# A change to a kernel

A Trainium2 kernel in raw Bass. Each change is traced through the code before it is run; then its result is given, and at the end why.

## The inputs

From the reference program:

~~~python
D_MODEL = 1024
BATCH = 1
SEQ = 256
DEPTH = 1
HEAD_DIM = 64
DIL_GROUPS = ((128, 1), (512, 4), (2048, 16))
A_HEADS_PER_GROUP = 4
A_HEADS = A_HEADS_PER_GROUP * len(DIL_GROUPS)
A_OUT = A_HEADS_PER_GROUP * HEAD_DIM
B_HEADS = 4
B_V_DIM = 2 * HEAD_DIM
B_OUT = B_HEADS * B_V_DIM
C_HEADS = 4
C_OUT = C_HEADS * HEAD_DIM
IDX_HEADS = 8
IDX_DIM = 64
TOPK_MAX = 256
D_FF = 2816
NUM_BUCKETS = 32
MAX_DISTANCE = 2048
BIAS_HEADS = A_HEADS + B_HEADS + C_HEADS
Q_BLOCK = 128
RMS_EPS = 1e-6
A_QKV_COLS = 3 * A_HEADS * HEAD_DIM
B_QK_COLS = 4 * B_HEADS * HEAD_DIM
B_V_COLS = B_HEADS * B_V_DIM
C_COLS = C_HEADS * HEAD_DIM + 2 * HEAD_DIM
IDX_COLS = IDX_HEADS * IDX_DIM + IDX_DIM + IDX_HEADS
GATE_COLS = 3 * D_MODEL
N_IN = A_QKV_COLS + B_QK_COLS + B_V_COLS + C_COLS + IDX_COLS + GATE_COLS
CTX_LEN = 256
GRID_W = 64
HY_WIDTH = 512
HY_BANDS = 16
HY_EMB = 2 * HY_BANDS + 1
HY_FILTER_ORDER = 64
HY_DECAY_TARGET = 1e-2
HY_DECAY_SHORT = 0.3
HY_DECAY_LONG = 1.5
def setup_inputs(seed=0):
    out = dict(first_inputs(seed))
    for name, value in second_inputs(seed + 1).items():
        if name != "x":
            out[name + "_2"] = value
    return out
def setup_inputs(seed=0):
    import zlib
    import numpy as np
    out = dict(_drawn_inputs(seed))
    spreads = {}
    factors = {'diff_lambda': 3.464,
     'hy_conv_b_2': 3.187,
     'hy_ffn_b1_2': 4.201,
     'hy_ffn_b2_2': 2.736,
     'hy_freq_2': 7.518,
     'rw_ln_b_2': 7.163}
    for name, (base, spread) in spreads.items():
        noise = np.random.default_rng([zlib.crc32(name.encode()), seed]).standard_normal(out[name].shape)
        drawn = base * np.exp(spread * noise) if base else spread * noise
        out[name] = jnp.asarray(drawn.astype(out[name].dtype))
    for name, factor in factors.items():
        out[name] = (out[name] * factor).astype(out[name].dtype)
    return out
~~~

## The kernel

This version passes the check below. Parts that the changes do not touch are left out, as marked.

~~~python
import math
from contextlib import ExitStack
import concourse.bass as bass
import numpy as np
from concourse import mybir
P = 128
T = 256
TT = T // P
D = 1024
KC = D // P
D_FF = 2816
FC = D_FF // P
# ... lines 13 to 20 left out
EPS = 1e-6
# ... lines 22 to 28 left out
NE, CAP, D_EXP = 16, 32, 2048
# ... lines 30 to 34 left out
AX_X = mybir.AxisListType.X
# ... lines 36 to 41 left out
        self.src, self.first = [], {}
    def mark(self, name):
        self.first[name] = len(self.src)
# ... lines 45 to 68 left out
        self.nc, self.ctx, self.phase, self.made = nc, ctx, phase, {}
# ... lines 70 to 80 left out
        self.eng, self.sem, self.n = eng, sem, 0
# ... lines 82 to 93 left out
    st = g.stream
# ... lines 95 to 99 left out
        dst = g.ring[:, i % R, 0:n]
# ... lines 101 to 112 left out
def split_hi(nc, g, act, i):
    s, n = i, g.stream.src[i][0]
    wait_tile(g, act, i)
    if s >= H:
        act.wait_ge(g.split_used, s - H + 1)
    nc.scalar.copy(g.whi[:, s % H, 0:n], g.ring[:, i % R, 0:n]).then_inc(g.hi_done, 1)
def split_lo(nc, g, dve, i):
    s, n = i, g.stream.src[i][0]
    dve.wait_ge(g.hi_done, s + 1)
    nc.vector.tensor_tensor(g.wlo[:, s % H, 0:n], g.ring[:, i % R, 0:n], g.whi[:, s % H, 0:n].bitcast(F32),
                            ALU.subtract).then_inc(g.tiles_split, 1)
def split_pair(g, pe, i, k):
    s, n = i, g.stream.src[i][0]
    pe.wait_ge(g.tiles_split, s + 1)
    return [w[:, s % H, 0:n].rearrange("p (k n) -> p k n", k=k) for w in (g.whi, g.wlo)]
def wait_used(g, eng, i):
    eng.wait_ge(g.split_used, i + 1)
# ... lines 130 to 136 left out
def product3(nc, out, lhs, rhs, start, stop, shared=False):
    nc.tensor.matmul(out, lhs[0], rhs[0], start=start, stop=False, skip_group_check=shared)
    nc.tensor.matmul(out, lhs[0], rhs[1], start=False, stop=False, skip_group_check=shared)
    return nc.tensor.matmul(out, lhs[1], rhs[0], start=False, stop=stop, skip_group_check=shared)
def rms_transposed(g, nc, S, src, dst, gain, shift):
    xn, ss, ps = g.xn, g.ss, g.ps
# ... lines 143 to 149 left out
        nc.vector.tensor_scalar(ss[:, 2:4], ss[:, 0:2], 1.0 / D, EPS, ALU.mult, ALU.add).then_inc(S["mean"], 1)
# ... lines 151 to 153 left out
            nc.vector.tensor_scalar(xn[:, t], src[:, t], ss[:, 4 + t:5 + t], None, ALU.mult).then_inc(S["normed"], 1)
# ... lines 155 to 181 left out
        self.nc, self.g, self.S, self.src, self.xn, self.j = nc, g, S, src, xn, j
# ... lines 183 to 201 left out
        t, half = q // 2, q % 2
# ... lines 203 to 207 left out
        t, half = q // 2, q % 2
# ... lines 209 to 229 left out
        self.nc, self.g, self.S, self.src, self.gain, self.pair, self.first = nc, g, S, src, gain, pair, first
    def quarter(self, q, k):
        t, half = self.order[q]
        kk = 4 * half + k
# ... lines 234 to 236 left out
        for q, (t, half) in enumerate(self.order):
# ... lines 238 to 244 left out
        nc, g, S = self.nc, self.g, self.S
# ... lines 246 to 258 left out
        nc, g, S = self.nc, self.g, self.S
# ... lines 260 to 268 left out
        nc.vector.tensor_scalar(g.ss[:, 2:4], g.ss[:, 0:2], 1.0 / D, EPS, ALU.mult, ALU.add).then_inc(S["mean"], 1)
# ... lines 270 to 273 left out
        S = Sems(nc, ctx, "setup")
# ... lines 275 to 280 left out
        block = ctx.enter_context(nc.Block(no_gpsimd_drain=True))
# ... lines 282 to 307 left out
        def _(sp):
            load_tiles(g, sp, R)
            sp.dma_start(buckets[:, 0:BIAS_HEADS], I["rel_bias"]).then_inc(S["buckets"], 16)
            sp.dma_start(buckets[:, BIAS_HEADS:], I["k_onehot"]).then_inc(S["buckets"], 16)
            sp.dma_start(dmask[:], I["k_dmask"]).then_inc(S["buckets"], 16)
            sp.dma_start(lamv[:, 0:256], I["diff_lambda"].rearrange("l a b -> l (a b)").to_broadcast([P, 256])
                         ).then_inc(S["lam"], 16)
            sp.wait_ge(S["dbias"], 1)
            sp.dma_start(g.bias_dram, dbias[:]).then_inc(S["stored"], 16)
            sp.wait_ge(S["stored"], 16)
        @block.tensor
        def _(pe):
            pe.wait_ge(S["rows"], n_rows[0])
            nc.tensor.transpose(g.ps[:, 0, 0:NA], rows[0:NA, 0, :], g.ident[0:NA, 0:NA])
            nc.tensor.transpose(g.ps[:, 1, 0:NB], rows[0:NB, 1, :], g.ident[0:NB, 0:NB]).then_inc(S["cols"], 1)
            pe.wait_ge(S["buckets"], 48)
            nc.tensor.matmul(g.ps[0:BIAS_HEADS, 2, 0:DIST], buckets[:, 0:BIAS_HEADS], buckets[:, BIAS_HEADS:],
                             start=True, stop=True).then_inc(S["bias_ps"], 1)
# ... lines 326 to 345 left out
        S = Sems(nc, ctx, name)
        side = beside(S, ctx, name) if beside else None
        late = [ctx.enter_context(nc.sbuf_tensor(f"{name}_late_{part}", [P, LATE, T], F32R)) for part in ("hi", "lo")]
        early = [ctx.enter_context(nc.sbuf_tensor(f"{name}_hid_{part}", [P, FC - LATE, T], F32R)) for part in ("hi", "lo")]
        silu = ctx.enter_context(nc.sbuf_tensor(f"{name}_silu", [P, 2, 2 * T], F32))
        tmp = ctx.enter_context(nc.sbuf_tensor(f"{name}_tmp", [P, 2 * T], F32))
        split_buffers(nc, ctx, g, name)
        xt, ps = g.xt2, g.ps
        first = g.stream.first[name]
# ... lines 355 to 359 left out
        block = ctx.enter_context(nc.Block(no_gpsimd_drain=True))
# ... lines 361 to 368 left out
        def _(sp):
            if side:
                side.start_loads(sp)
                for k in range(2 * pairs):
                    load_tiles(g, sp, first + k + R + 1)
                    side.load(sp, k)
                side.load_context(sp)
            load_tiles(g, sp, down0 + pairs + R)
            if side:
                side.store(sp)
# ... lines 379 to 497 left out
        S = Sems(nc, ctx, "mix")
        def sb(name, shape):
            return ctx.enter_context(nc.sbuf_tensor(name, shape, F32))
        pr = sb("proj", [P, TT, N_IN])
        ps = g.ps
# ... lines 503 to 511 left out
            def _(sp):
                load_tiles(g, sp, in0 + n_in + R)
            @block.tensor
            def _(pe):
                entry.pe(pe)
                for k in range(n_in):
                    if k >= 4:
                        pe.wait_ge(S1["copied"], k - 3)
                    column_product(nc, g, pe, in0 + k, ps[:, k % 4, :], entry if k == 0 else None)
# ... lines 521 to 525 left out
            def _(act):
                entry.act(act)
                act.wait_ge(S1["rstd"], 1)
                def copy(k):
                    wait_used(g, act, in0 + k)
                    dst, src = copy_out(k)
                    for t in range(TT):
                        ins = nc.scalar.activation(dst[:, t], src[:, t], ACT.Copy, scale=g.ss[:, 6 + t:7 + t])
                    ins.then_inc(S1["copied"], 1)
                with_splits(lambda i: split_hi(nc, g, act, i) if i >= in0 + 2 else None, tiles, copy)
            @block.vector
            def _(dve):
                entry.dve(dve)
                for i in tiles[2:]:
                    split_lo(nc, g, dve, i)
# ... lines 541 to 544 left out
        S = Sems(nc, ctx, "att")
        def sb(name, shape):
            return ctx.enter_context(nc.sbuf_tensor(name, shape, F32))
        ps = g.ps
# ... lines 549 to 559 left out
            def _(sp):
                skew = bass.AP(tensor=g.bias_dram.tensor, offset=0, ap=[[1, P], [DIST, BIAS_HEADS], [1, T]])
                sp.dma_start(g.bias[:], skew).then_inc(S1["skewed"], 16)
                sp.dma_start(flip[:], g.I["k_flip"]).then_inc(S1["skewed"], 16)
# ... lines 564 to 594 left out
            def _(pool):
                pool.wait_ge(S1["inverse"], 1)
                for n in (1, 3, 5):
                    nc.gpsimd.tensor_tensor(*scaled(n), ALU.mult).then_inc(S1["unit1"], 1)
# ... lines 599 to 607 left out
                    nc.vector.tensor_reduce(hs[:, t, h0:h0 + heads], s3, AX_X, ALU.add).then_inc(S1["summed"], 1)
                dve.wait_ge(S1["summed"], len(parts))
                nc.vector.tensor_scalar(hs[:, :, 0:45], hs[:, :, 0:45], 1.0 / HD, EPS, ALU.mult, ALU.add).then_inc(S1["mean"], 1)
# ... lines 611 to 662 left out
        S = Sems(nc, ctx, "idx")
        def sb(name, shape):
            return ctx.enter_context(nc.sbuf_tensor(name, shape, F32))
        relu = sb("relu", [P, 2, 2, T])
        wix = sb("wix", [P, TT, IDX_HEADS])
        ps = g.ps
        block = ctx.enter_context(nc.Block(no_gpsimd_drain=True))
# ... lines 670 to 682 left out
        def _(act):
            for i, (t, m) in enumerate(pairs):
                nk = causal_keys(t)[0]
                act.wait_ge(S["raw"], i + 1)
                if i >= 2:
                    act.wait_ge(S["added"], 2 * (i - 1))
                b = 2 * (i % 2)
                nc.scalar.activation(relu[:, i % 2, :, 0:nk], ps[:, b:b + 2, 0:nk], ACT.Relu, scale=HD ** -0.5).then_inc(S["relu"], 1)
# ... lines 691 to 713 left out
        ch(nc.vector.match_replace(out=wk, in_to_replace=top[:], in_values=src, imm_value=-3e38))
# ... lines 715 to 731 left out
        S = Sems(nc, ctx, "sm")
        def sb(name, shape):
            return ctx.enter_context(nc.sbuf_tensor(name, shape, F32))
        lg = sb("logits", [P, 2, 4, T])
        pt = sb("probs_t", [P, 2, 8, P])
        st = sb("stats", [P, 2, 16])
        rden = sb("rden", [P, 4, 4])
        ps, o = g.ps, g.o
        top, cnt = sb("top", [P, 8]), sb("cnt", [P, 4])
        work, sel = pr[:, 0, T:2 * T], pr[:, 0, 2 * T:5 * T].rearrange("p (k n) -> p k n", k=3)
        steps = [(u, h0 + h, t) for u in "ab" for h0 in (0, 2) for t in range(TT) for h in range(2)] + [("c", 0, t) for t in range(TT)]
        block = ctx.enter_context(nc.Block(no_gpsimd_drain=True))
# ... lines 744 to 925 left out
def column_product(nc, g, pe, i, bank, entry=None):
# ... lines 927 to 942 left out
def turn_rows(nc, g, pe, S, src, dst_name, n, bank0=0):
    q = 0
    for t in range(TT):
        for half in range(n // 4):
# ... lines 947 to 953 left out
def turned_place(g, dst, q, n, bank0=0):
    t, half = q // (n // 4), q % (n // 4)
    return (dst[:, 4 * half:4 * half + 4, P * t:P * t + P],
            g.ps[:, bank0 + q % 2, :].rearrange("p (k n) -> p k n", k=4))
def turned_hi(nc, g, act, S, pair, dst_name, n, bank0=0):
    for q in range(TT * n // 4):
        act.wait_ge(S[dst_name + "_turned"], q + 1)
        nc.scalar.copy(*turned_place(g, pair[0], q, n, bank0)).then_inc(S[dst_name + "_hi"], 1)
def turned_lo(nc, g, dve, S, pair, dst_name, n, bank0=0):
    for q in range(TT * n // 4):
        dve.wait_ge(S[dst_name + "_hi"], q + 1)
        lo, src = turned_place(g, pair[1], q, n, bank0)
        hi = turned_place(g, pair[0], q, n, bank0)[0]
        nc.vector.tensor_tensor(lo, src, hi.bitcast(F32), ALU.subtract).then_inc(S[dst_name], 1)
def mixer_out(nc, g, pr):
    with ExitStack() as ctx:
        S = Sems(nc, ctx, "mo")
        def sb(name, shape):
            return ctx.enter_context(nc.sbuf_tensor(name, shape, F32))
        ps, o = g.ps, g.o
        split_buffers(nc, ctx, g, "mixout")
        y, tmp, sq = pr[:, :, 0:D], pr[:, :, D:2 * D], pr[:, :, 2 * D:2 * D + 512]
        st = sb("st", [P, TT, 8])
        dnorm = col(g, "diff_out_norm")
        br0 = g.stream.first["w_branch_a"]
        out0 = g.stream.first["w_out"]
        a, c, b0, b1 = range(br0, br0 + 4)
        block = ctx.enter_context(nc.Block(no_gpsimd_drain=True))
# ... lines 982 to 991 left out
        def summed(bank, t):
            return ps[:, bank + 2 * t:bank + 2 * t + 2, :].rearrange("p b n -> p (b n)")
        @block.sync
        def _(sp):
            load_tiles(g, sp, out0 + 4 + R)
        @block.scalar
        def _(act):
            def hi_o(q):
                act.wait_ge(S["ot_turned"], q + 1)
                dst, from_ = turned_o(0, q)
# ... lines 1002 to 1005 left out
            def gates(branch):
# ... lines 1007 to 1036 left out
        def _(pool):
            for t in range(TT):
                pool.wait_ge(S["gated"], 3 + t)
                nc.gpsimd.tensor_tensor(y[:, t], y[:, t], tmp[:, t], ALU.add).then_inc(S["y_ac"], 1)
        @block.vector
        def _(dve):
            ch = Chain(dve, S["dve"])
            v = nc.vector
            def lo_o(q):
                dve.wait_ge(S["ot_hi"], q + 1)
                dst, from_ = turned_o(1, q)
                hi = turned_o(0, q)[0].bitcast(F32)
# ... lines 1049 to 1059 left out
            def lo_y(q):
                dve.wait_ge(S["yt_hi"], q + 1)
                dst, from_ = turned_y(1, q)
                v.tensor_tensor(dst, from_, turned_y(0, q)[0].bitcast(F32), ALU.subtract).then_inc(S["yt"], 1)
# ... lines 1064 to 1068 left out
            v.tensor_scalar(st[:, :, 0:4], st[:, :, 0:4], 1.0 / P, EPS, ALU.mult, ALU.add).then_inc(S["mean"], 1)
# ... lines 1070 to 1081 left out
            for t in range(TT):
                gate("c", t, tmp[:, t], 0).then_inc(S["gated"], 1)
            split_lo(nc, g, dve, b1)
            def add_b(t):
                dve.wait_ge(S["y_ac"], t + 1)
                ch(gate("b", t, tmp[:, t], 4))
                v.tensor_tensor(y[:, t], y[:, t], tmp[:, t], ALU.add).then_inc(S["y"], 1)
# ... lines 1089 to 1098 left out
            for t in range(TT):
                if t:
                    wait_used(g, dve, out0 + 3)
# ... lines 1102 to 1106 left out
        def _(pe):
            def turn(src, t, chunks, bank, turned):
                for n, k in enumerate(chunks):
                    mm = nc.tensor.transpose(ps[:, bank, P * n:P * n + P], src[:, t, P * k:P * k + P], g.ident[:])
                mm.then_inc(S[turned], 1)
# ... lines 1112 to 1122 left out
            part(a, 1, 0, 4, True, True).then_inc(g.split_used, 1)
# ... lines 1124 to 1128 left out
            part(c, 1, 6, 0, True, True).then_inc(g.split_used, 1)
# ... lines 1130 to 1133 left out
            part(b0, 1, 2, 4, True, False).then_inc(g.split_used, 1)
# ... lines 1135 to 1137 left out
            part(b1, 1, 4, 4, False, True).then_inc(g.split_used, 1)
# ... lines 1139 to 1141 left out
            for half in range(2):
                turn(y, 1, range(4 * half, 4 * half + 4), 2 + half, "yt_turned")
            part(out0 + 1, 0, 2, 4, False, False)
            pe.wait_ge(S["yt"], 3)
            part(out0, 1, 0, 4, True, False).then_inc(g.split_used, 1)
            part(out0 + 1, 1, 2, 4, False, False).then_inc(g.split_used, 1)
            pe.wait_ge(S["yt"], 4)
            part(out0 + 2, 0, 4, 4, False, False)
            part(out0 + 3, 0, 6, 4, False, True).then_inc(S["first_summed"], 1)
            part(out0 + 2, 1, 4, 4, False, False).then_inc(g.split_used, 1)
            part(out0 + 3, 1, 6, 4, False, True).then_inc(g.split_used, 1)
def token_product(nc, g, pe, lhs, i0, n_tiles, k0=0):
    for m in range(n_tiles):
        w = split_pair(g, pe, i0 + m, 2)
        for c in range(2):
            k = 2 * m + c
            for t in range(TT):
                for n in range(2):
# ... lines 1160 to 1165 stand in the diff
    g.ps = ctx.enter_context(nc.psum_tensor("ps", [P, 8, 512], F32))
    g.ring = sb("ring", [P, R, WT])
    g.ident, g.va, g.vb = sb("ident", [P, P]), sb("va", [P, NA]), sb("vb", [P, NB])
    g.ones = sb("ones", [P, T])
    g.lam, g.ss = sb("lam", [P, 1]), sb("ss", [P, 8])
    g.x, g.xquarter = sb("x", [P, TT, D]), sb("xquarter", [P, 4, P])
    g.xt2 = [ctx.enter_context(nc.sbuf_tensor(f"xt_{part}", [P, KC, T], F32R)) for part in ("hi", "lo")]
    g.tile_loaded = [ctx.enter_context(nc.semaphore(f"tile_loaded_{i}")) for i in range(R)]
    g.hi_done, g.tiles_split, g.split_used = (
        ctx.enter_context(nc.semaphore(n)) for n in ("hi_done", "tiles_split", "split_used"))
# ... lines 1176 to 1190 left out
def first_block(nc, g, I, ctx, dump=None):
    with ExitStack() as mine:
        def sb(name, shape):
            return mine.enter_context(nc.sbuf_tensor(name, shape, F32))
        g.o, g.bias = sb("o", [P, TT, D]), sb("bias", [P, BIAS_HEADS, T])
        g.xn = g.o
# ... lines 1197 to 1204 left out
def constants():
    ident = np.eye(P, dtype=np.float32)
# ... lines 1207 to 1224 left out
CH = 32
NCH = T // CH
PAIRS = 4
# ... lines 1228 to 1231 left out
TPE = 3 * KC
ER = 16
EXPERTS_PER_TURN = 2
# ... lines 1235 to 1249 left out
class Modulation:
    steps = {k: 2 if k in (2, 5, 8, 11, 14) else 1 for k in range(2, 21)}
    TAPS, NORM, LAST, SPEC = 6, 12, 13, 14
    def __init__(self, nc, g, I, S, ctx, name):
        def sb(nm, shape, scope=ctx):
            return scope.enter_context(nc.sbuf_tensor(f"{name}_{nm}", shape, F32))
        self.nc, self.g, self.I, self.S, self.ps = nc, g, I, S, g.ps
# ... lines 1257 to 1262 left out
        self.csil, self.rows, self.sel = sb("csil", [P, KC, 32]), sb("mod_rows", [P, 2, 256]), sb("mod_sel", [P, 2])
        self.post, self.slot = sb("post", [P, 2, KC]), sb("mod_tile", [P, WT])
        self.post_rows = sb("post_rows", [2 * KC, P])
        self.cx = self.slot[:].rearrange("p (t n) -> p t n", t=TT)
        self.normed = Normed(nc, g, S, self.cx, g.xn, 1)
# ... lines 1268 to 1275 left out
        I, S = self.I, self.S
        sp.dma_start(self.sel[:], I["k_modsel"]).then_inc(S["sel"], 16)
        for dst, src in ((self.feat[:], I["k_feat"]), (self.w1[:], I["hy_ffn_w1_2"][0]), (self.w2[:], I["hy_ffn_w2_2"][0]),
                         (self.w3[:], I["hy_ffn_w3_2"][0])):
            sp.dma_start(dst, src).then_inc(S["ffn_in"], 16)
        for dst, src in ((self.fz[:], I["k_fz"].rearrange("(t p) n -> p t n", p=P)),
                         (self.decay[:], I["k_decay"].rearrange("(t p) n -> p t n", p=P))):
# ... lines 1283 to 1298 left out
        S = self.S
# ... lines 1300 to 1303 left out
        S, ps, mm_, fz = self.S, self.ps, self.nc.tensor.matmul, self.fz
# ... lines 1305 to 1395 left out
        S, nc, g = self.S, self.nc, self.g
# ... lines 1397 to 1400 left out
        S, nc = self.S, self.nc
# ... lines 1402 to 1421 left out
        S, tt = self.S, self.nc.gpsimd.tensor_tensor
        ch = Chain(pool, S["pool"])
# ... lines 1424 to 1431 left out
        S, g, ps, v, arg, k2 = self.S, self.g, self.ps, self.nc.vector, self.arg, self.k2
# ... lines 1433 to 1466 left out
        S, g, v = self.S, self.g, self.nc.vector
# ... lines 1468 to 1473 left out
            v.tensor_tensor(self.post[:, j], m3[:, KC * m:KC * m + KC, 0], col(g, name, 0, KC), ALU.mult).then_inc(S["post"], 1)
# ... lines 1475 to 1481 left out
def feature_product(g, nc, pe, S, i0, n_chunks, x, banks=4, after={}):
# ... lines 1483 to 1502 left out
def mix_neighbours(v, ch, dst, src, own, prev, nxt, add=None):
# ... lines 1504 to 1514 left out
    def __init__(self, nc, g, I, S, sb, keys, banks, squares=None):
        self.nc, self.g, self.I, self.S, self.keys, self.banks = nc, g, I, S, keys, banks
# ... lines 1517 to 1554 left out
        kk = self.g.kk[:].rearrange("p c t -> p (c t)")
# ... lines 1556 to 1559 left out
        S = Sems(nc, ctx, "ctx")
        def sb(name, shape):
            return ctx.enter_context(nc.sbuf_tensor(name, shape, F32))
        raw = sb("ctx_raw", [P, 9, T])
        normed = Normed(nc, g, S, g.x, g.xn, 0)
# ... lines 1565 to 1570 left out
        def _(sp):
            units.load(sp)
            load_tiles(g, sp, i0 + 5)
            load_lora(g, sp, I, 0)
            load_tiles(g, sp, i0 + 5 + R)
        @block.tensor
        def _(pe):
            feature_product(g, nc, pe, S, i0, 9, g.xt2, after={7: units.pe_sums, 8: units.pe_back})
        @block.gpsimd
        def _(pool):
            normed.pool(pool)
            pool.wait_ge(S["keys_mixed"], PAIRS)
            units.pool(pool)
# ... lines 1584 to 1628 left out
        def sb(name, shape):
            return ctx.enter_context(nc.sbuf_tensor("pj_" + name, shape, F32))
# ... lines 1631 to 1642 left out
        def _(sp):
            for dst, src in ((fz[:], I["k_fz"].rearrange("(t p) n -> p t n", p=P)), (gi[:], I["k_gi"].rearrange("(k p) n -> p k n", p=P)),
                             (alt[:], I["k_alt"])):
                sp.dma_start(dst, src).then_inc(S["consts"], 16)
            units.load(sp)
            load_lora(g, sp, I, 0)
            load_tiles(g, sp, i0 + nf // 2 + R)
# ... lines 1650 to 1652 left out
            def turn(pe):
                pe.wait_ge(S["z"], 1)
                for t in range(TT):
                    for c in range(4):
                        mm = nc.tensor.transpose(ps[:, 4 + t, P * c:P * c + P], zh[:, 4 + c, P * t:P * t + P], g.ident[:])
                mm.then_inc(S["zturn"], 1)
# ... lines 1659 to 1686 left out
        def _(pool):
            pool.wait_ge(S["mixed"], 8)
            nc.gpsimd.tensor_tensor(zh[:, 4:8], zh[:, 4:8], zh[:, 8:12], ALU.mult).then_inc(S["z"], 1)
            pool.wait_ge(S["mixed"], 16)
            units.pool(pool)
# ... lines 1692 to 1764 left out
        def sb(n, shape):
            return ctx.enter_context(nc.sbuf_tensor(f"{name}_{n}", shape, F32))
# ... lines 1767 to 1780 left out
        def sb(nm, shape):
            return ctx.enter_context(nc.sbuf_tensor(f"{name}i_{nm}", shape, F32))
# ... lines 1783 to 1801 left out
            def _(sp):
                sp.wait_ge(S["lora"], 1)
                load_lora(g, sp, I, 1)
# ... lines 1805 to 1919 left out
        def sb(nm, shape):
            return ctx.enter_context(nc.sbuf_tensor(f"{name}c_{nm}", shape, F32))
# ... lines 1922 to 2168 left out
class States:
# ... lines 2170 to 2174 left out
    def pe_step(self, pe, n):
# ... lines 2176 to 2178 left out
        if n < self.moves:
            for par in range(2):
                lo = HD * par
# ... lines 2182 to 2194 left out
        for pr in range(PAIRS):
            for par in range(2):
                lo = HD * par
# ... lines 2198 to 2223 left out
def recurrence_states(nc, g, store, part, st, ctx_only, name, d):
    with ExitStack() as ctx:
        S = Sems(nc, ctx, name + "s")
        states = States(nc, g, S, store, part, st, ctx_only, d)
        normed = Normed(nc, g, S, g.x, g.xn, 0) if ctx_only else None
        block = ctx.enter_context(nc.Block(no_gpsimd_drain=True))
        @block.tensor
        def _(pe):
            for n in range(NCH):
                states.pe_step(pe, n)
                if normed and n < 4:
                    normed.pe(pe, n)
        if normed:
            @block.scalar
            def _(act):
                for q in range(4):
                    normed.act_hi(act, q)
# ... lines 2241 to 2251 left out
def merge_phase(nc, g, I, z, yh, store):
    with ExitStack() as ctx:
        S = Sems(nc, ctx, "mg")
        def sb(name, shape):
            return ctx.enter_context(nc.sbuf_tensor("mg_" + name, shape, F32))
        gates, post = sb("gates", [P, TT, 2 * D]), sb("post", [P, D])
        lng, lnb, gup = sb("lng", [P, RW_WIDTH]), sb("lnb", [P, RW_WIDTH]), sb("gup", [P, RW_WIDTH])
        hsel = sb("hsel", [P, 2])
        slg, q = sb("slg", [P, T]), sb("q", [P, PAIRS, T])
# ... lines 2261 to 2263 left out
        mixed, tmp = sb("mixed", [P, TT, D]), sb("tmp", [P, TT, D])
        ss = sb("ss", [P, 8])
        y, vt = store["y"], store["v"]
        ps, v = g.ps, nc.vector
        i0, hy0, rw0, out0 = (g.stream.first[n] for n in ("w_gates", "hy_proj", "rw_proj", "w_out_2"))
# ... lines 2269 to 2271 left out
        def branch_rows(part, t):
            return (g.xt2[part][:, PAIRS:2 * PAIRS, P * t:P * t + P], ps[:, 1 + t, :].rearrange("p (c n) -> p c n", c=PAIRS))
        @block.sync
        def _(sp):
            for dst, src in ((lng[:], I["rw_ln_g_2"].to_broadcast([P, RW_WIDTH])), (lnb[:], I["rw_ln_b_2"].to_broadcast([P, RW_WIDTH])),
# ... lines 2277 to 2285 stand in the diff
                column_product(nc, g, pe, i0 + i, ps[:, i % 2, :])
            pe.wait_ge(S["consts"], 80)
            pe.wait_ge(S["slg"], 1)
            pe.wait_ge(S["q"], 1)
            pe.wait_ge(S["gates"], 8)
            for t in range(TT):
                mm_(ps[:, 2 + t, :], slg[:, P * t:P * t + P], gup[:], start=True, stop=True)
# ... lines 2293 to 2296 left out
            token_product(nc, g, pe, g.xt2, hy0, 2)
            pe.wait_ge(S["yrw"], 1)
            for t in range(TT):
                for c in range(PAIRS):
# ... lines 2301 to 2321 stand in the diff
                if k >= 2:
                    gate(k - 2)
            nc.scalar.copy(g.xt2[0][:, 0:4], yh[:]).then_inc(S["yh_hi"], 1)
            for i in (hy0 + 2, hy0 + 3, hy0 + 4):
                split_hi(nc, g, act, i)
# ... lines 2327 to 2342 stand in the diff
            for i in range(3):
                split_lo(nc, g, dve, i0 + i)
            for c in range(PAIRS):
                ch(v.scalar_tensor_tensor(q[:, c], z[:, c], col(g, "rw_r_k_2", c), store["kmod"][:, c], ALU.mult, ALU.mult))
            v.memset(ss[:, 6:8], 0.0).then_inc(S["q"], 1)
            ch(v.tensor_reduce(st[:, :, 0], heads(y), AX_X, ALU.add))
            ch(v.tensor_scalar(st[:, :, 0], st[:, :, 0], 1.0 / HD, None, ALU.mult))
            for t in range(TT):
                m3 = st[:, t, 0].unsqueeze(2).to_broadcast([P, RW_HEADS, HD])
                ch(v.tensor_tensor(cen[:, t].rearrange("p (h e) -> p h e", e=HD), y[:, t].rearrange("p (h e) -> p h e", e=HD), m3, ALU.subtract))
            ch(v.tensor_tensor(sq, cen[:], cen[:], ALU.mult))
            ch(v.tensor_reduce(st[:, :, 1], heads(sq), AX_X, ALU.add))
            v.tensor_scalar(st[:, :, 1], st[:, :, 1], 1.0 / HD, LN_EPS, ALU.mult, ALU.add).then_inc(S["var"], 1)
            for i in (3, 4):
                split_lo(nc, g, dve, i0 + i)
            dve.wait_ge(S["root"], 1)
            ch(v.reciprocal(st[:, :, 2], st[:, :, 2]))
# ... lines 2360 to 2365 left out
            for i in range(5, 10):
                split_lo(nc, g, dve, i0 + i)
            dve.wait_ge(S["yh_hi"], 1)
            v.tensor_tensor(g.xt2[1][:, 0:4], yh[:], g.xt2[0][:, 0:4].bitcast(F32), ALU.subtract).then_inc(S["yh"], 1)
            split_lo(nc, g, dve, hy0 + 2)
# ... lines 2371 to 2374 left out
                ch(v.tensor_tensor(y3, vt[:, t].rearrange("p (h e) -> p h e", e=HD), st[:, t, 3].unsqueeze(2).to_broadcast([P, RW_HEADS, HD]), ALU.mult))
                ch(v.tensor_tensor(y[:, t], y[:, t], cen[:, t], ALU.add))
                ins = v.tensor_tensor(y[:, t], y[:, t], ps[:, 2 + t, :], ALU.mult)
                ins.then_inc(S["yrw"], 1) if t else ch(ins)
# ... lines 2379 to 2408 stand in the diff
def load_expert_tile(nc, g, sp, I, e, j, n):
    slot = expert_slot(g, n)
    if j < 2 * KC:
        w = I[("exp_w1_2", "exp_w3_2")[j // KC]][0].rearrange("e (k p) f -> p (e k) f", p=P)
# ... lines 2413 to 2418 left out
def router_phase(nc, g, I, xet, mt, aff):
    with ExitStack() as ctx:
        S = Sems(nc, ctx, "rt")
        def sb(name, shape):
            return ctx.enter_context(nc.sbuf_tensor("rt_" + name, shape, F32))
# ... lines 2424 to 2432 stand in the diff
            sp.dma_start(rw[:], I["router_w_2"][0].rearrange("(k p) e -> p k e", p=P)).then_inc(S["consts"], 16)
            sp.dma_start(iota[:], I["k_iota"]).then_inc(S["consts"], 16)
            for j in range(ER):
# ... lines 2436 to 2494 stand in the diff
        S = Sems(nc, ctx, "ex")
        def sb(name, shape):
            return ctx.enter_context(nc.sbuf_tensor("ex_" + name, shape, F32))
        xe = sb("xe", [P, KC, CAP])
        silu, hid, ht = sb("silu", [P, 512]), sb("hid", [P, 512]), sb("ht", [P, 4, P])
        wsel, wselt = sb("wsel", [P, TT, 4, CAP]), sb("wselt", [P, T])
        iota, ye, zero = sb("iota", [P, CAP]), sb("ye", [P, 512]), sb("zero", [P, 512])
        ss, post, tmp = sb("ss", [P, 8]), sb("post", [P, D]), sb("tmp", [P, TT, D])
# ... lines 2503 to 2505 left out
        turn = EXPERTS_PER_TURN * TPE
        def loaded(ee, n):
            return ee * (16 * turn // ER) + 16 * (n // ER + 1)
        @block.sync
        def _(sp):
            sp.dma_start(iota[:], I["k_iota"]).then_inc(S["consts"], 16)
            sp.dma_start(post[:], g.post_dram[0:1, 1].to_broadcast([P, D])).then_inc(S["consts"], 16)
# ... lines 2513 to 2515 left out
            with sp.Fori(1, NE // EXPERTS_PER_TURN) as ee:
                for n in range(turn):
                    sp.wait_ge(used, ee * turn + (n - ER + 1))
# ... lines 2519 to 2570 left out
        def _(act):
            with act.Fori(0, NE) as e:
# ... lines 2573 to 2575 left out
                nc.scalar.copy(wselt[:], ps[:, 6, 0:T]).then_inc(S["wselt"], 1)
                act.wait_ge(S["hturn"], e + 1)
                nc.scalar.copy(ht[:], ps[:, 6, :].rearrange("p (c q) -> p c q", c=4)).then_inc(S["ht"], 1)
                act.wait_ge(used, e * TPE + TPE)
                nc.scalar.copy(ye[:], ps[:, 7, :]).then_inc(S["ye"], 1)
            act.wait_ge(S["added"], NE)
            for t in range(TT):
                nc.scalar.activation(tmp[:, t].rearrange("p (b n) -> p b n", b=2), ps[:, 2 * t:2 * t + 2, :], ACT.Square,
                                     accum_out=ss[:, t:t + 1]).then_inc(S["ss"], 1)
            act.wait_ge(S["mean"], 1)
            nc.scalar.activation(ss[:, 4:6], ss[:, 2:4], ACT.Sqrt).then_inc(S["root"], 1)
        @block.vector
        def _(dve):
# ... lines 2589 to 2591 left out
            def prepare(e, static):
                one = (lambda x, i, n: x[:, :, i:i + n]) if static else (lambda x, i, n: x[:, :, bass.ds(i, n)])
                v.tensor_copy(xe[:], one(xet, e * CAP, CAP)).then_inc(S["xe"], 1)
# ... lines 2595 to 2614 left out
            for t in range(TT):
                bank = ps[:, 2 * t:2 * t + 2, :].rearrange("p b n -> p (b n)")
                ch(v.scalar_tensor_tensor(tmp[:, t], bank, ss[:, 4 + t:5 + t], post[:], ALU.mult, ALU.mult))
                v.tensor_tensor(g.x[:, t], g.x[:, t], tmp[:, t], ALU.add).then_inc(S["done"], 1)
def second_block(nc, g, I, out_dram, dump=None):
    with ExitStack() as ctx:
        def sb(name, shape):
            return ctx.enter_context(nc.sbuf_tensor(name, shape, F32))
        g.mod, g.scale, g.shift, g.own = sb("mod", [P, 96]), sb("scale", [P, 3, KC]), sb("shift", [P, 3, KC]), sb("own", [P, RWC])
        with ExitStack() as rec:
            def sr(name, shape):
                return rec.enter_context(nc.sbuf_tensor(name, shape, F32))
# ... lines 2627 to 2630 left out
            with ExitStack() as c1:
                g.xn = c1.enter_context(nc.sbuf_tensor("xn", [P, TT, D], F32))
# ... lines 2633 to 2643 left out
            with ExitStack() as c1:
                g.xn = c1.enter_context(nc.sbuf_tensor("xn_lat", [P, TT, D], F32))
# ... lines 2646 to 2656 left out
        xet, mt, aff = sb("xet", [P, KC, NE * CAP]), sb("mt", [P, TT, NE]), sb("aff", [P, TT, NE])
        with ExitStack() as c1:
            g.xn = c1.enter_context(nc.sbuf_tensor("xn_moe", [P, TT, D], F32))
            router_phase(nc, g, I, xet, mt, aff)
        expert_phase(nc, g, I, xet, mt, aff, out_dram)
def constants_2():
    f32 = np.float32
    sel = np.zeros((P, 2), f32)
# ... lines 2665 to 2736 left out
~~~

## The check

Each version is built for the chip and then run in the instruction-level simulator with its race detector on. The run must end, and the outputs must be finite and agree with the reference within bounds. A version can fail by a data race, a semaphore race, a deadlock, NaN or inf, wrong values, a read of memory that it has not written, or a refusal by the build. The simulator fills memory that was never written with NaN and refuses most reads of bytes that still belong to an earlier tile. The race detector takes semaphore waits and drains, with what follows from them, as order. Queue order serves between TensorE's matmuls and transposes, except in the row-tile case below; on another engine it does not order a compute instruction's write after an earlier compute instruction's read, whatever the distance. It also counts as data races, when nothing orders them, two engines on one PSUM bank and 32-partition quadrant, reads included; two matmuls from different row tiles of one tiling mode into one bank and quadrant; and two Pool instructions in which different Q7 cores both read or both write the same 16 partitions, the cores being counted from each operand's start partition. A wait on an engine's compute instruction covers its earlier compute instructions. Most reads of SBUF or PSUM bytes last written under another tensor's name are refused, padding included.

## Change 1, to the kernel above

~~~diff
--- before.py
+++ after.py
@@ -1160,6 +1160,13 @@
                     mm = product3(nc, g.ps[:, 4 + 2 * t + n, :], [x[:, k0 + k, P * t:P * t + P] for x in lhs],
                                   [x[:, c, 512 * n:512 * n + 512] for x in w], k == 0, k == 2 * n_tiles - 1)
         mm.then_inc(g.split_used, 1)
+def tile_product(nc, g, pe, lhs, i, t, k, first, last):
+    w = split_pair(g, pe, i, 2)
+    for c in range(2):
+        for n in range(2):
+            mm = product3(nc, g.ps[:, 4 + 2 * t + n, :], [x[:, k + c, P * t:P * t + P] for x in lhs],
+                          [x[:, c, 512 * n:512 * n + 512] for x in w], first and c == 0, last and c == 1)
+    return mm
 def allocate(nc, ctx, g):
     def sb(name, shape):
         return ctx.enter_context(nc.sbuf_tensor(name, shape, F32))
@@ -2277,9 +2284,25 @@
                              (gup[:], I["rw_g_up_2"][0]), (hsel[:], I["k_headsel"]), (post[:], g.post_dram[0:1, 0].to_broadcast([P, D]))):
                 sp.dma_start(dst, src).then_inc(S["consts"], 16)
             load_tiles(g, sp, out0 + 4 + R)
+        def turned_mixed(part, q):
+            return (g.xt2[part][:, 4 * (q % 2):4 * (q % 2) + 4, P * (q // 2):P * (q // 2) + P],
+                    ps[:, q, :].rearrange("p (k n) -> p k n", k=4))
+        def summed(t):
+            return ps[:, 4 + 2 * t:6 + 2 * t, :].rearrange("p b n -> p (b n)")
+        def wait_sum(eng, t, last, n):
+            if t:
+                wait_used(g, eng, last)
+            else:
+                eng.wait_ge(S["first_tile"], n)
         @block.tensor
         def _(pe):
             mm_ = nc.tensor.matmul
+            def turn(t):
+                for half in range(2):
+                    for k in range(4):
+                        kk = 4 * half + k
+                        mm = nc.tensor.transpose(ps[:, 2 * t + half, P * k:P * k + P], mixed[:, t, P * kk:P * kk + P], g.ident[:])
+                    mm.then_inc(S["mt_turned"], 1)
             for i in range(8):
                 if i >= 2:
                     pe.wait_ge(S["gates"], i - 1)
@@ -2301,21 +2324,36 @@
                     mm = nc.tensor.transpose(ps[:, 1 + t, P * c:P * c + P], y[:, t, P * c:P * c + P], g.ident[:])
             mm.then_inc(S["yturn"], 1)
             pe.wait_ge(S["yt"], 2)
-            pe.wait_ge(S["hy_read"], 2)
-            token_product(nc, g, pe, g.xt2, rw0, 2, PAIRS)
-            pe.wait_ge(S["mixed"], TT)
-            turn_rows(nc, g, pe, S, mixed, "mt", KC)
+            for t in range(TT):
+                pe.wait_ge(S["hy_read"], t + 1)
+                tile_product(nc, g, pe, g.xt2, rw0, t, PAIRS, True, False).then_inc(*((g.split_used, 1) if t else (S["first_half"], 1)))
+                if t:
+                    pe.wait_ge(S["mixed"], 1)
+                    turn(0)
+                tile_product(nc, g, pe, g.xt2, rw0 + 1, t, PAIRS + 2, False, True).then_inc(*((g.split_used, 1) if t else (S["first_tile"], 1)))
+            pe.wait_ge(S["mt"], 1)
+            tile_product(nc, g, pe, g.xt2, out0, 0, 0, True, False)
+            pe.wait_ge(S["mixed"], 2)
+            turn(1)
+            tile_product(nc, g, pe, g.xt2, out0 + 1, 0, 2, False, False)
+            pe.wait_ge(S["mt"], 3)
+            tile_product(nc, g, pe, g.xt2, out0, 1, 0, True, False).then_inc(g.split_used, 1)
+            tile_product(nc, g, pe, g.xt2, out0 + 1, 1, 2, False, False).then_inc(g.split_used, 1)
             pe.wait_ge(S["mt"], 4)
-            token_product(nc, g, pe, g.xt2, out0, 4)
+            tile_product(nc, g, pe, g.xt2, out0 + 2, 0, 4, False, False)
+            tile_product(nc, g, pe, g.xt2, out0 + 3, 0, 6, False, True).then_inc(S["first_tile"], 1)
+            tile_product(nc, g, pe, g.xt2, out0 + 2, 1, 4, False, False).then_inc(g.split_used, 1)
+            tile_product(nc, g, pe, g.xt2, out0 + 3, 1, 6, False, True).then_inc(g.split_used, 1)
         @block.scalar
         def _(act):
-            nc.scalar.activation(slg[:], z[:, 13, :], ACT.Sigmoid).then_inc(S["slg"], 1)
             def gate(i):
                 wait_used(g, act, i0 + i)
                 nc.scalar.activation(gates[:, :, 256 * i:256 * i + 256],
                                      ps[:, i % 2, :].rearrange("p (t n) -> p t n", t=TT), ACT.Sigmoid).then_inc(S["gates"], 1)
             for k in range(10):
                 split_hi(nc, g, act, i0 + k)
+                if k == 1:
+                    nc.scalar.activation(slg[:], z[:, 13, :], ACT.Sigmoid).then_inc(S["slg"], 1)
                 if k == 4:
                     act.wait_ge(S["var"], 1)
                     nc.scalar.activation(st[:, :, 2], st[:, :, 1], ACT.Sqrt).then_inc(S["root"], 1)
@@ -2327,16 +2365,23 @@
             act.wait_ge(S["yturn"], 1)
             for t in range(TT):
                 nc.scalar.copy(*branch_rows(0, t)).then_inc(S["yt_hi"], 1)
-            for i in (out0 + 1, out0 + 2):
+            split_hi(nc, g, act, out0 + 1)
+            def hi(q):
+                act.wait_ge(S["mt_turned"], q + 1)
+                nc.scalar.copy(*turned_mixed(0, q)).then_inc(S["mt_hi"], 1)
+            for q in range(4):
+                hi(q)
+            for i in (out0 + 2, out0 + 3):
                 split_hi(nc, g, act, i)
-            turned_hi(nc, g, act, S, g.xt2, "mt", KC)
-            split_hi(nc, g, act, out0 + 3)
-            wait_used(g, act, out0 + 3)
-            for t in range(TT):
-                nc.scalar.activation(tmp[:, t].rearrange("p (b n) -> p b n", b=2), ps[:, 4 + 2 * t:6 + 2 * t, :], ACT.Square,
-                                     accum_out=ss[:, t:t + 1]).then_inc(S["ss"], 1)
-            act.wait_ge(S["mean"], 1)
-            nc.scalar.activation(ss[:, 4:6], ss[:, 2:4], ACT.Sqrt).then_inc(S["root2"], 1)
+            for t in range(TT):
+                wait_sum(act, t, out0 + 3, 2)
+                nc.scalar.activation(tmp[:, t], summed(t), ACT.Square, accum_out=ss[:, t:t + 1]).then_inc(S["ss"], 1)
+                act.wait_ge(S["mean"], t + 1)
+                nc.scalar.activation(ss[:, 4 + t:5 + t], ss[:, 2 + t:3 + t], ACT.Sqrt).then_inc(S["root2"], 1)
+                act.wait_ge(S["x"], t + 1)
+                nc.scalar.activation(tmp[:, t], g.x[:, t], ACT.Square, accum_out=g.ss[:, t:t + 1]).then_inc(S["next_ss"], 1)
+                act.wait_ge(S["next_mean"], t + 1)
+                nc.scalar.activation(g.ss[:, 4 + t:5 + t], g.ss[:, 2 + t:3 + t], ACT.Sqrt).then_inc(S["next_root"], 1)
         @block.vector
         def _(dve):
             ch = Chain(dve, S["dve"])
@@ -2379,30 +2424,41 @@
             split_lo(nc, g, dve, hy0 + 3)
             wait_used(g, dve, hy0 + 1)
             for t in range(TT):
-                bank = ps[:, 4 + 2 * t:6 + 2 * t, :].rearrange("p b n -> p (b n)")
-                v.tensor_tensor(mixed[:, t], bank, gates[:, t, 0:D], ALU.mult).then_inc(S["hy_read"], 1)
+                v.tensor_tensor(mixed[:, t], summed(t), gates[:, t, 0:D], ALU.mult).then_inc(S["hy_read"], 1)
             for t in range(TT):
                 dve.wait_ge(S["yt_hi"], t + 1)
                 lo, src = branch_rows(1, t)
                 v.tensor_tensor(lo, src, branch_rows(0, t)[0].bitcast(F32), ALU.subtract).then_inc(S["yt"], 1)
+            def mix(t):
+                wait_sum(dve, t, rw0 + 1, 1)
+                ch(v.tensor_tensor(tmp[:, t], summed(t), gates[:, t, D:2 * D], ALU.mult))
+                v.tensor_tensor(mixed[:, t], mixed[:, t], tmp[:, t], ALU.add).then_inc(S["mixed"], 1)
+            def lo(q):
+                dve.wait_ge(S["mt_hi"], q + 1)
+                dst, from_ = turned_mixed(1, q)
+                v.tensor_tensor(dst, from_, turned_mixed(0, q)[0].bitcast(F32), ALU.subtract).then_inc(S["mt"], 1)
+            mix(0)
             split_lo(nc, g, dve, out0)
-            wait_used(g, dve, rw0 + 1)
-            for t in range(TT):
-                bank = ps[:, 4 + 2 * t:6 + 2 * t, :].rearrange("p b n -> p (b n)")
-                ch(v.tensor_tensor(tmp[:, t], bank, gates[:, t, D:2 * D], ALU.mult))
-                v.tensor_tensor(mixed[:, t], mixed[:, t], tmp[:, t], ALU.add).then_inc(S["mixed"], 1)
-            for i in (out0 + 1, out0 + 2):
+            lo(0)
+            lo(1)
+            mix(1)
+            split_lo(nc, g, dve, out0 + 1)
+            lo(2)
+            lo(3)
+            for i in (out0 + 2, out0 + 3):
                 split_lo(nc, g, dve, i)
-            turned_lo(nc, g, dve, S, g.xt2, "mt", KC)
-            split_lo(nc, g, dve, out0 + 3)
-            dve.wait_ge(S["ss"], TT)
-            v.tensor_scalar(ss[:, 2:4], ss[:, 0:2], 1.0 / D, EPS, ALU.mult, ALU.add).then_inc(S["mean"], 1)
-            dve.wait_ge(S["root2"], 1)
-            ch(v.reciprocal(ss[:, 4:6], ss[:, 4:6]))
-            for t in range(TT):
-                bank = ps[:, 4 + 2 * t:6 + 2 * t, :].rearrange("p b n -> p (b n)")
-                ch(v.scalar_tensor_tensor(tmp[:, t], bank, ss[:, 4 + t:5 + t], post[:], ALU.mult, ALU.mult))
-                ch(v.tensor_tensor(g.x[:, t], g.x[:, t], tmp[:, t], ALU.add))
+            for t in range(TT):
+                one = slice(t, t + 1)
+                dve.wait_ge(S["ss"], t + 1)
+                v.tensor_scalar(ss[:, 2 + t:3 + t], ss[:, one], 1.0 / D, EPS, ALU.mult, ALU.add).then_inc(S["mean"], 1)
+                dve.wait_ge(S["root2"], t + 1)
+                ch(v.reciprocal(ss[:, 4 + t:5 + t], ss[:, 4 + t:5 + t]))
+                ch(v.scalar_tensor_tensor(tmp[:, t], summed(t), ss[:, 4 + t:5 + t], post[:], ALU.mult, ALU.mult))
+                v.tensor_tensor(g.x[:, t], g.x[:, t], tmp[:, t], ALU.add).then_inc(S["x"], 1)
+                dve.wait_ge(S["next_ss"], t + 1)
+                v.tensor_scalar(g.ss[:, 2 + t:3 + t], g.ss[:, one], 1.0 / D, EPS, ALU.mult, ALU.add).then_inc(S["next_mean"], 1)
+                dve.wait_ge(S["next_root"], t + 1)
+                ch(v.reciprocal(g.ss[:, 6 + t:7 + t], g.ss[:, 4 + t:5 + t]))
 def expert_slot(g, n):
     i = n % ER
     return g.ring[:, i, :] if i < R else g.ex_ring[:, i - R, :]
@@ -2424,9 +2480,12 @@
         rw, iota = sb("w", [P, KC, NE]), sb("iota", [P, CAP])
         st, at = sb("st", [P, TT, 4]), sb("at", [NE, T])
         work, top, cnt, sel = sb("work", [NE, T]), sb("top", [NE, 8]), sb("cnt", [NE, 4]), sb("sel", [NE, 3, T])
-        pick, xt = sb("pick", [P, TT, NE, CAP]), sb("xt", [P, KC, T])
+        with ExitStack() as early:
+            xt = early.enter_context(nc.sbuf_tensor("rt_xt", [P, KC, T], F32))
+        xn_lo, xn_hi = (ctx.enter_context(nc.sbuf_tensor(f"rt_xn_{part}", [P, TT, D], F32R)) for part in ("lo", "hi"))
+        pick = ctx.enter_context(nc.sbuf_tensor("rt_pick", [P, TT, NE, CAP], F32R))
         ps, v = g.ps, nc.vector
-        act_n, dve_n, pe_n = rms_transposed(g, nc, S, g.x, xt, g.scale[:, 2, :], g.shift[:, 2, :])
+        gain, shift = g.scale[:, 2, :], g.shift[:, 2, :]
         block = ctx.enter_context(nc.Block(no_gpsimd_drain=True))
         @block.sync
         def _(sp):
@@ -2436,59 +2495,87 @@
                 load_expert_tile(nc, g, sp, I, 0, j, j)
         @block.tensor
         def _(pe):
-            pe_n(pe)
+            for t in range(TT):
+                pe.wait_ge(S["normed"], t + 1)
+                for k in range(KC):
+                    mm = nc.tensor.transpose(ps[:, k // 2, T * (k % 2) + P * t:T * (k % 2) + P * t + P], g.xn[:, t, P * k:P * k + P], g.ident[:])
+            mm.then_inc(S["turned"], 1)
+            pe.wait_ge(S["xt_even"], 2)
+            pe.wait_ge(S["xt_odd"], 2)
             pe.wait_ge(S["consts"], 32)
             for t in range(TT):
                 for k in range(KC):
-                    mm = nc.tensor.matmul(ps[:, 2, NE * t:NE * t + NE], xt[:, k, P * t:P * t + P], rw[:, k], start=k == 0, stop=k == KC - 1)
+                    mm = nc.tensor.matmul(ps[:, 4, NE * t:NE * t + NE], xt[:, k, P * t:P * t + P], rw[:, k], start=k == 0, stop=k == KC - 1)
             mm.then_inc(S["logits"], 1)
             pe.wait_ge(S["aff"], 1)
             for t in range(TT):
-                mm = nc.tensor.transpose(ps[0:NE, 3, P * t:P * t + P], aff[:, t], g.ident[:])
+                mm = nc.tensor.transpose(ps[0:NE, 5, P * t:P * t + P], aff[:, t], g.ident[:])
             mm.then_inc(S["afft"], 1)
             pe.wait_ge(S["slots"], 1)
             for t in range(TT):
-                mm = nc.tensor.transpose(ps[:, 4, NE * t:NE * t + NE], sel[:, 0, P * t:P * t + P], g.ident[0:NE, 0:NE])
+                mm = nc.tensor.transpose(ps[:, 6, NE * t:NE * t + NE], sel[:, 0, P * t:P * t + P], g.ident[0:NE, 0:NE])
             mm.then_inc(S["slott"], 1)
             pe.wait_ge(S["pick"], TT)
+            pe.wait_ge(S["xn_lo"], TT)
             for k in range(KC):
-                if k >= 2:
-                    pe.wait_ge(S["xet"], k - 1)
+                if k >= 4:
+                    pe.wait_ge(S["xet"], k - 3)
                 for t in range(TT):
-                    mm = nc.tensor.matmul(ps[:, 5 + k % 2, :], g.xn[:, t, P * k:P * k + P], pick[:, t].rearrange("p e s -> p (e s)"),
-                                          start=t == 0, stop=t == TT - 1)
+                    for n, x in enumerate((xn_hi, xn_lo)):
+                        mm = nc.tensor.matmul(ps[:, k % 4, :], x[:, t, P * k:P * k + P], pick[:, t].rearrange("p e s -> p (e s)"),
+                                              start=t == 0 and n == 0, stop=t == TT - 1 and n == 1)
                 mm.then_inc(S["gathered"], 1)
         @block.scalar
         def _(act):
-            act_n(act)
+            act.wait_ge(S["turned"], 1)
+            for k in (1, 3, 5, 7):
+                ins = nc.scalar.activation(xt[:, k], ps[:, k // 2, T * (k % 2):T * (k % 2) + T], ACT.Identity,
+                                           scale=gain[:, k:k + 1], bias=shift[:, k:k + 1])
+                if k > 3:
+                    ins.then_inc(S["xt_odd"], 1)
             act.wait_ge(S["max"], 1)
             for t in range(TT):
-                nc.scalar.activation(aff[:, t], ps[:, 2, NE * t:NE * t + NE], ACT.Exp, bias=st[:, t, 1:2],
+                nc.scalar.activation(aff[:, t], ps[:, 4, NE * t:NE * t + NE], ACT.Exp, bias=st[:, t, 1:2],
                                      accum_out=st[:, t, 2:3]).then_inc(S["exp"], 1)
+            for t in range(TT):
+                nc.scalar.copy(xn_hi[:, t], g.xn[:, t]).then_inc(S["xn_hi"], 1)
+        @block.gpsimd
+        def _(pool):
+            pool.wait_ge(S["logits"], 1)
+            for t in range(TT):
+                pool.wait_ge(S["xn_hi"], t + 1)
+                nc.gpsimd.tensor_tensor(xn_lo[:, t], g.xn[:, t], xn_hi[:, t].bitcast(F32), ALU.subtract).then_inc(S["xn_lo"], 1)
         @block.vector
         def _(dve):
             ch = Chain(dve, S["dve"])
-            dve_n(dve, ch)
+            for t in range(TT):
+                v.tensor_scalar(g.xn[:, t], g.x[:, t], g.ss[:, 6 + t:7 + t], None, ALU.mult).then_inc(S["normed"], 1)
+            dve.wait_ge(S["turned"], 1)
+            for k in (0, 2, 4, 6):
+                ins = v.tensor_scalar(xt[:, k], ps[:, k // 2, T * (k % 2):T * (k % 2) + T], gain[:, k:k + 1], shift[:, k:k + 1],
+                                      ALU.mult, ALU.add)
+                if k > 2:
+                    ins.then_inc(S["xt_even"], 1)
             dve.wait_ge(S["logits"], 1)
-            ch(v.tensor_reduce(st[:, :, 0], ps[:, 2, 0:2 * NE].rearrange("p (t e) -> p t e", t=TT), AX_X, ALU.max))
+            ch(v.tensor_reduce(st[:, :, 0], ps[:, 4, 0:2 * NE].rearrange("p (t e) -> p t e", t=TT), AX_X, ALU.max))
             v.tensor_scalar(st[:, :, 1], st[:, :, 0], -1.0, None, ALU.mult).then_inc(S["max"], 1)
             dve.wait_ge(S["exp"], TT)
             ch(v.reciprocal(st[:, :, 3], st[:, :, 2]))
             v.tensor_tensor(aff[:], aff[:], st[:, :, 3:4].to_broadcast([P, TT, NE]), ALU.mult).then_inc(S["aff"], 1)
             dve.wait_ge(S["afft"], 1)
-            ch(v.tensor_copy(at[:], ps[0:NE, 3, 0:T]))
+            ch(v.tensor_copy(at[:], ps[0:NE, 5, 0:T]))
             first_by_rank(nc, ch, at[:], work[:], top, sel, cnt, CAP, g.ones[0:NE, :])
             ch(v.tensor_tensor_scan(sel[:, 2], g.ones[0:NE, :], sel[:, 0], 0.0, ALU.mult, ALU.add))
             v.tensor_tensor(sel[:, 0], sel[:, 0], sel[:, 2], ALU.mult).then_inc(S["slots"], 1)
             dve.wait_ge(S["slott"], 1)
             dve.wait_ge(S["consts"], 32)
-            ch(v.tensor_copy(mt[:], ps[:, 4, 0:2 * NE].rearrange("p (t e) -> p t e", t=TT)))
+            ch(v.tensor_copy(mt[:], ps[:, 6, 0:2 * NE].rearrange("p (t e) -> p t e", t=TT)))
             for t in range(TT):
                 v.tensor_tensor(pick[:, t], mt[:, t].unsqueeze(2).to_broadcast([P, NE, CAP]),
                                 iota[:].unsqueeze(1).to_broadcast([P, NE, CAP]), ALU.is_equal).then_inc(S["pick"], 1)
             for k in range(KC):
                 dve.wait_ge(S["gathered"], k + 1)
-                v.tensor_scalar(xet[:, k, :], ps[:, 5 + k % 2, :], g.scale[:, 2, k:k + 1], g.shift[:, 2, k:k + 1],
+                v.tensor_scalar(xet[:, k, :], ps[:, k % 4, :], g.scale[:, 2, k:k + 1], g.shift[:, 2, k:k + 1],
                                 ALU.mult, ALU.add).then_inc(S["xet"], 1)
 def expert_phase(nc, g, I, xet, mt, aff, out_dram):
     with ExitStack() as ctx:
~~~

### Trace

1. Hunks in order.
- 1160: new `tile_product`, one weight tile for one token tile `t`, banks `4+2t+n`.
- 2277: helpers `turned_mixed` (bank `q`, `xt2` chunks `4*(q%2)..+4`, tokens of `q//2`), `summed`, `wait_sum`, `turn(t)` (banks `2t+half`, `mt_turned`).
- 2301: merge TensorE tail interleaved per token tile; `first_half`, `first_tile`, `mt`, `split_used`; `slg` Sigmoid moved to `k == 1`.
- 2327: ScalarE `hi(q)`, per-tile norm, next norm into `g.ss`.
- 2379: VectorE `mix`, `lo`, per-tile epilogue, `g.ss[:, 6:8]`.
- 2424: router: `rt_xt` in a scope closed at once, new `rt_xn_lo`, `rt_xn_hi`, `rt_pick` as F32R; `rms_transposed` dropped.
- 2436: router transposes into banks 0-3, logits bank 4, banks 5 and 6, gather on `k % 4`; ScalarE and VectorE evacuate `xt`; new Pool block.

2. Merge, banks 4-7. `hy_read >= t+1` precedes the `rw0` product for tile t, closing the VectorE read of `summed(t)`. `mix(0)` waits `first_tile >= 1`; `mix(1)` waits `split_used >= rw0+2`, raised by the t=1 product of `rw0+1`. Do the `out0` products overwrite banks that `mix` still reads? For t=0, `mixed >= 1` was waited before `turn(0)`; for t=1, `mixed >= 2` before `turn(1)`. Both closed. `split_used` rises once per tile in order: rw0, rw0+1, out0 to out0+3.

3. Merge, `xt2` overwrite. `hi(1)` writes chunks 4..7, tokens 0..127, which the t=0 `rw` products read; those precede `turn(0)` on TensorE and `mt_turned >= 2` covers them. The t=1 `rw0+1` product reads tokens 128..255, disjoint bytes. `hi(3)` writes chunks 4..7 of tokens 128..255 after `turn(1)`, issued after that product. `turn(0)` overwrites bank 1, last read for `yt`; `pe.wait_ge(S["yt"], 2)` closes it. Banks 2 and 3 were read by the `yrw` multiply and `branch_rows`, covered by the `yrw` and `yt` waits.

4. Merge, cycles. By `for i in range(5, 10)` with `hy0 = i0+8`, then `hy0+2`, `hy0+3`: rw0 = hy0+2, out0 = hy0+4. VectorE order: mix(0), split_lo(out0), lo(0), lo(1), mix(1), split_lo(out0+1), lo(2), lo(3), then out0+2, out0+3. TensorE needs `mt >= 1` and tile out0, then `mixed >= 2`, tile out0+1, `mt >= 3`, `mt >= 4`, each produced ahead of its need. ScalarE runs `split_hi(out0+1)` before `hi(0)`; it waits `split_used >= out0+2-H`. If H is 4, that is rw0, met by the hy product. The value of H is left out. `split_hi(out0+3)` then needs out0, met by the t=1 `rw0+1` product. No cycle shows.

5. Merge epilogue. ScalarE writes `tmp[:, 0]` after `first_tile >= 2`, which follows `mixed >= 2`. It reads banks 4-5 while TensorE writes 6-7, different banks. VectorE reads `summed(t)` only after `ss` and `root2`. The second Square into `tmp[:, t]` waits `x >= t+1`. `next_ss`, `next_mean`, `next_root` chain the `g.ss` columns t, 2+t, 4+t, 6+t. The router reads `g.ss[:, 6+t]` on VectorE after a `ch`-wrapped reciprocal; the body of `Chain` is left out.

6. Router, bank map of the turn. TensorE writes chunk k to `ps[:, k // 2, T*(k%2) + P*t ...]`: k=0 goes to bank 0 columns 0..255, k=1 to bank 0 columns 256..511, k=2 and 3 to bank 1, k=4 and 5 to bank 2, k=6 and 7 to bank 3. All use 128 partitions, so all four quadrants. One increment follows: `turned` = 1.

7. Router, the two readers. ScalarE: `act.wait_ge(S["turned"], 1)`, then k = 1, 3, 5, 7 reading banks 0, 1, 2, 3. VectorE: `dve.wait_ge(S["turned"], 1)`, then k = 0, 2, 4, 6 reading banks 0, 1, 2, 3. Does any wait order ScalarE's read of bank 0 against VectorE's? ScalarE's only wait before its loop is `turned`, and its next is `max`, after the loop. VectorE's only wait is `turned`, its next `logits`. `xt_odd` and `xt_even` are waited only by TensorE. Both engines are released by the same increment and start on bank 0. The Trainium skill, page "PSUM — Partial Sum Buffer", states that a ScalarE read and a VectorE read of one bank and quadrant collide even on disjoint columns, and that the guard must be by bank, not by address. The check counts this pairing as a data race, reads included. All four banks carry the unordered pair, on every schedule.

8. Router, aliasing. `rt_xt` is 8·256·4 = 8192 bytes and is freed at once; `rt_xn_lo` is 2·1024·4 = 8192 bytes and, allocated next, can take the same bytes. Is `xt` still read when `xn_lo` is written? Pool waits `logits >= 1`, attached to the last matmul reading `xt`, so the write follows. `xt` is fully written under its own name before those matmuls through `xt_even >= 2` (k=4, 6) and `xt_odd >= 2` (k=5, 7), which cover the earlier instructions. Whether the builder accepts use of `xt` after its scope closes, the Trainium skill does not say. Space grows by about 8 KiB; the total cannot be formed.

9. Router, the rest. Logits in bank 4: VectorE reduces, raises `max`, ScalarE reads after `max`. `xn_hi` reads `g.xn`, ordered through `normed` and `turned`. The two Pool instructions use all 128 partitions from partition 0, each core on its own 16, SBUF only. The Pool instruction writes an F32R tile, where `split_lo` does so from VectorE; the Trainium skill does not say whether Pool may. Gather: k=0..3 reuse banks 0-3 after the `xt_*` waits; k=4 waits `xet >= 1`, k=7 waits `xet >= 4`, each the reader of that bank. `xn_lo >= 2` covers `xn_hi` through Pool's waits. Both matmul operands are F32R.

10. Weighing. The merge tail closes on every printed access. The router's evacuation of `xt` puts ScalarE and VectorE on banks 0 to 3 with nothing between them, certain on every schedule and met at the first instructions after `turned`. A build refusal over the closed scope, the F32R output on Pool or space would come earlier, but no printed line shows one. The forecast is a data race, a PSUM bank conflict between ScalarE and VectorE reads on bank 0.

Verdict before the run: it fails with a data race (chance of passing: 7 in 100).

### Result

The version failed with a data race.

~~~text
PsumBankConflict: PSUM bank conflict (core 0): Activation READ(ps) and the earlier DVE READ(ps) both use PSUM bank 0, partitions 0-31, and nothing orders them: the earlier instruction is DVE instruction #1161 and engine Activation is only synchronized with DVE instructions through #1160.
Prior Instruction I-15428 : DVE TensorScalarPtr wait:S[rt_turned]>=1 out=[dt.float32@rt_xt_set:[[2048, 128], [1, 256]]] in=[dt.float32@ps_set:[[4096, 128], [1, 256]], dt.float32@scale_set+16:[[24, 128], [1, 1]], dt.float32@shift_set+16:[[24, 128], [1, 1]]] op0=AluOpType.mult reverse0=False op1=AluOpType.add reverse1=False apply_transpose=False is_tensor_scalar_addr=False is_scalar_tensor_tensor=False is_tensor_tensor_scan=False negate_second_output=False 
Current Instruction I-15407 : ACT Activation wait:S[rt_turned]>=1 out=[dt.float32@rt_xt_set+256:[[2048, 128], [1, 256]]] in=[dt.float32@ps_set+256:[[4096, 128], [1, 256]], dt.float32@shift_set+17:[[24, 128], [1, 1]], dt.float32@scale_set+17:[[24, 128], [1, 1]], 0] func=ActivationFunctionType.Identity 
~~~

## Trying a fix

Step 7 found this fault. The DVE read at `ps_set`, scalars at +16, is VectorE's k=0. The Activation read at `ps_set+256`, scalars at +17, is ScalarE's k=1. Both wait only `rt_turned` >= 1, and bank 0 holds both chunks. Even and odd chunks need separate banks.

~~~diff
--- before.py
+++ after.py
@@ -2499,5 +2499,6 @@
                 pe.wait_ge(S["normed"], t + 1)
                 for k in range(KC):
-                    mm = nc.tensor.transpose(ps[:, k // 2, T * (k % 2) + P * t:T * (k % 2) + P * t + P], g.xn[:, t, P * k:P * k + P], g.ident[:])
+                    c = T * (k // 2 % 2) + P * t
+                    mm = nc.tensor.transpose(ps[:, 2 * (k % 2) + k // 4, c:c + P], g.xn[:, t, P * k:P * k + P], g.ident[:])
             mm.then_inc(S["turned"], 1)
             pe.wait_ge(S["xt_even"], 2)
@@ -2530,5 +2531,6 @@
             act.wait_ge(S["turned"], 1)
             for k in (1, 3, 5, 7):
-                ins = nc.scalar.activation(xt[:, k], ps[:, k // 2, T * (k % 2):T * (k % 2) + T], ACT.Identity,
+                c = T * (k // 2 % 2)
+                ins = nc.scalar.activation(xt[:, k], ps[:, 2 + k // 4, c:c + T], ACT.Identity,
                                            scale=gain[:, k:k + 1], bias=shift[:, k:k + 1])
                 if k > 3:
@@ -2553,5 +2555,6 @@
             dve.wait_ge(S["turned"], 1)
             for k in (0, 2, 4, 6):
-                ins = v.tensor_scalar(xt[:, k], ps[:, k // 2, T * (k % 2):T * (k % 2) + T], gain[:, k:k + 1], shift[:, k:k + 1],
+                c = T * (k // 2 % 2)
+                ins = v.tensor_scalar(xt[:, k], ps[:, k // 4, c:c + T], gain[:, k:k + 1], shift[:, k:k + 1],
                                       ALU.mult, ALU.add)
                 if k > 2:
~~~

Chunks 0, 2, 4, 6 now fill banks 0 and 1, read only by VectorE, while 1, 3, 5, 7 fill banks 2 and 3, read only by ScalarE. Each bank holds two disjoint 256-column halves. No semaphore count or tensor size changes, and the gather still follows both `xt_*` waits. What remains is a fault hidden later in the router, such as the reused `rt_xt` bytes or the F32R gather; both trace as ordered, so a pass is likely. Chance of passing: 88 in 100.

The patched version passed the check.

The pass confirms that the split by bank cures the fault; all three edits ran together, and the patched version was not run on a chip. Both readers keep their overlap and no wait is added. "Even and odd chunks need separate banks" is too strong: an order between the readers would also do. "read only by ScalarE" holds for the evacuation alone, as VectorE later reads `ps[:, k % 4, :]`.

## Why change 1 failed

The deciding rule is in the message and in the Trainium skill, page "PSUM — Partial Sum Buffer", which agree: two engines may not use one bank and quadrant at once, reads on disjoint columns included.

Before the change the evacuation went through `rms_transposed`, whose body is mostly left out, so how its PSUM reads were ordered cannot be read here.

A chip's results would be harmed where the two streams overlap: that page reports a collision error and mostly wrong data for the readers.

The trace in hindsight. The forecast was right. Steps 6 and 7 decided it, and both hold. Step 4 rested on a guessed H of 4 and on tile offsets inferred from loop bounds; step 5 rested on the unseen `Chain`. The first run reached the race detector, so the build accepted `rt_xt` after its scope closed, the F32R output on Pool and the added space, which settles those doubts of steps 8 and 9 for the build. The patched version keeps the merge order, the `rt_xt` lines and the gather of the change, and it passed, so in the simulator the merge ends without a deadlock and the reused bytes and the F32R gather bring no refusal, race or value out of bounds. The value of H and the body of `Chain` stay unread.

To carry over. When a PSUM evacuation is split between ScalarE and VectorE, map each engine's loop indices to banks: with `k // 2` as the bank, an even/odd split puts both engines on every bank, while a split into halves keeps their banks apart. The rule is for any two engines that access one bank and 32-partition quadrant, reads included: another bank, another quadrant or an order between the two satisfies it.
